# A change to a kernel

A Trainium2 kernel in raw Bass. Each change is traced through the code before it is run; then its result is given, and at the end why.

## The inputs

From the reference program:

~~~python
D_MODEL = 1024
BATCH = 1
SEQ = 256
DEPTH = 2
DEC_BATCH = 8
DEC_SEQ = 1
PAST_LEN = 2048
PAGE_SIZE = 128
MIX_DIM = 2 * D_MODEL
RWKV_DIM = MIX_DIM // 2
RWKV_HEAD = 64
RWKV_HEADS = RWKV_DIM // RWKV_HEAD
DECAY_LORA = 64
AAA_LORA = 64
GATE_LORA = 160
RWKV_PROJ = 3 * RWKV_DIM + DECAY_LORA + AAA_LORA + GATE_LORA
RWKV_GN_EPS = 64e-5
SC_DIM = MIX_DIM // 4
SC_WIDTH = 3
SC_PROJ = 3 * SC_DIM
SSM_DIM = MIX_DIM // 4
SSM_HEADDIM = 64
SSM_HEADS = SSM_DIM // SSM_HEADDIM
SSM_GROUPS = 2
SSM_STATE = 128
SSM_CONV = 4
SSM_CONV_DIM = SSM_DIM + 2 * SSM_GROUPS * SSM_STATE
SSM_PROJ = SSM_DIM + SSM_CONV_DIM + SSM_HEADS
SSD_CHUNK = 128
IN_COLS = RWKV_PROJ + SC_PROJ + SSM_PROJ
D_FF = 2816
NORM_EPS = 1e-6
kernel_name = 'hymba_rwkv7_shortconv_mamba2_macaron_step'
~~~

The reference program's inputs, by name, type and shape:

~~~text
x_prompt: float32 [1, 256, 1024]
x_sample: float32 [8, 1, 1024]
state_rwkv_shift: float32 [2, 8, 3360]
state_rwkv_wkv: float32 [2, 8, 16, 64, 64]
state_sc_buf: float32 [2, 8, 2, 512]
state_ssm_conv: float32 [2, 8, 3, 1024]
state_ssm: float32 [2, 8, 8, 64, 128]
norm_ffn1: float32 [2, 1024]
ffn1_w_in: float32 [2, 1024, 5632]
ffn1_w_out: float32 [2, 2816, 1024]
norm_mix: float32 [2, 1024]
w_in: float32 [2, 1024, 6440]
rwkv_mu: float32 [2, 3360]
rwkv_w0: float32 [2, 1024]
rwkv_w2: float32 [2, 64, 1024]
rwkv_a0: float32 [2, 1024]
rwkv_a2: float32 [2, 64, 1024]
rwkv_g2: float32 [2, 160, 1024]
rwkv_k_k: float32 [2, 1024]
rwkv_k_a: float32 [2, 1024]
rwkv_r_k: float32 [2, 16, 64]
rwkv_ln_w: float32 [2, 1024]
rwkv_ln_b: float32 [2, 1024]
sc_conv_w: float32 [2, 3, 512]
sc_norm: float32 [2, 512]
ssm_conv_w: float32 [2, 4, 1024]
ssm_conv_b: float32 [2, 1024]
ssm_dt_bias: float32 [2, 8]
ssm_A_log: float32 [2, 8]
ssm_D: float32 [2, 8]
ssm_norm: float32 [2, 512]
w_out: float32 [2, 2048, 1024]
norm_ffn2: float32 [2, 1024]
ffn2_w_in: float32 [2, 1024, 5632]
ffn2_w_out: float32 [2, 2816, 1024]
norm_final: float32 [1024]
~~~

## The kernel

This version passes the check below. Parts that the changes do not touch are left out, as marked.

~~~python
from contextlib import ExitStack
import numpy as np
import concourse.bass as bass
from concourse import mybir
F32 = mybir.dt.float32
F32R = mybir.dt.float32r
ALU = mybir.AluOpType
ACT = mybir.ActivationFunctionType
AX = mybir.AxisListType
P = 128
D = 1024
T = 256
NS = 8
N = T + NS
# ... lines 15 to 19 left out
RT = 8
RWKV_PROJ = 3 * D + 64 + 64 + 160
XT = 27
SC = 512
ST = SC // P
# ... lines 25 to 27 left out
MT = 2 * KT
# ... lines 29 to 37 left out
ROWS_B = (("sc_conv_w", 12), ("sc_norm", 4), ("ssm_conv_w", 32), ("ssm_conv_b", 8), ("ssm_norm", 4))
# ... lines 39 to 63 left out
    at, where = 0, {}
# ... lines 65 to 73 left out
class Part:
    def __init__(self, program):
        self.program = program
        self.slot = next(program, None)
    def go(self, slot):
        while self.slot is not None and self.slot <= slot:
            self.slot = next(self.program, None)
    def finish(self):
        while self.slot is not None:
            self.slot = next(self.program, None)
class Stage:
# ... lines 85 to 92 left out
    def s(self, name):
        if name not in self.named:
            self.named[name] = self.sem(name)
        return self.named[name]
    def sb(self, name, shape, dt=F32):
        return self.ctx.enter_context(self.nc.sbuf_tensor(f"{self.tag}_{name}", shape, dt))
# ... lines 99 to 109 left out
class Stream:
    RING = 4
    def __init__(self, st, kp, pieces, halves, raw_ring=4, on_dve=None, buffers=None):
# ... lines 113 to 125 left out
        for n, h in enumerate(halves):
            self.last[h[0]] = n
        for p, dmas in enumerate(pieces):
# ... lines 129 to 171 left out
class Env:
    def const(self, name):
        at, n = CONST_WHERE[name]
        return self.cst[:, at:at + n]
    def col(self, name, i=0, n=1):
        return self.cols[:, COL[name] + i:COL[name] + i + n]
class Norm:
    def __init__(self, st, env, tag, gain, bank, h_hi, h_lo, rs, sq, rt, x_ready=None):
        self.env, self.gain, self.bank, self.x_ready = env, gain, bank, x_ready
# ... lines 181 to 197 left out
    def dve_fold(self, dve):
        dve.wait_ge(self.squared, 1)
        for i, w in enumerate((4, 2, 1)):
# ... lines 201 to 236 left out
class Ffn:
    def __init__(self, st, env, tag, ws, base, norm, place, bank_free, following=None, side=None, mean_after=1):
        self.env, self.ws, self.base, self.norm, self.bank_free = env, ws, base, norm, bank_free
        self.following, self.side, self.mean_after = following, side, mean_after
        at = 0
        self.buf = {}
        for name, shape, dt in FFN_BUFFERS:
            self.buf[name] = place(f"{tag}_{name}", at, shape, dt)
# ... lines 245 to 249 left out
    def pool(self, pool):
        for n in range(self.base, self.base + FFN_OUT):
            if not self.ws.on_dve[n]:
                self.ws.split_lo(pool, n)
    def act(self, act):
        ws, base, buf = self.ws, self.base, self.buf
# ... lines 256 to 264 left out
        for m in range(FT):
            ws.split_hi(act, base + 2 * m + 4)
            silu(m)
            ws.split_hi(act, base + 2 * m + 5)
# ... lines 269 to 273 left out
        for i, n in enumerate(range(FFN_IN, FFN_OUT)):
            ws.split_hi(act, base + n + 4)
# ... lines 276 to 280 left out
    def dve(self, dve):
        ws, base, buf, env, rs = self.ws, self.base, self.buf, self.env, self.norm.rs
        sg, hid, gn, pr, g_hi, g_lo = (buf[k] for k in ("silu_gate", "inner", "gate_normed", "out_scaled", "hid_hi", "hid_lo"))
        dve.wait_ge(self.norm.inverted, 1)
        def gate(m):
            dve.wait_ge(ws.used, base + 2 * m + 1)
# ... lines 287 to 289 left out
        def hidden(m):
            dve.wait_ge(self.silu_done, m + 1)
            dve.wait_ge(ws.used, base + 2 * m + 2)
# ... lines 293 to 299 left out
        for m in range(FT):
            gate(m)
            hidden(m)
            ws.split_lo(dve, base + 2 * m + 5)
# ... lines 304 to 308 left out
        for mt in range(KT):
            n = base + FFN_IN + 6 * (mt // 2) + 4 + mt % 2
# ... lines 311 to 330 left out
    def pe(self, pe):
        ws, base, env, norm = self.ws, self.base, self.env, self.norm
        g_hi, g_lo = self.buf["hid_hi"], self.buf["hid_lo"]
        for n in range(FFN_IN):
# ... lines 335 to 339 left out
            ws.product(pe, base + n, env.ps[:, n % 4, 0:N], norm.h_hi, norm.h_lo, ready=norm.pe_ready(pe) if n == 0 else None)
# ... lines 341 to 344 left out
        for n in range(FFN_IN, FFN_OUT):
# ... lines 346 to 356 left out
            ws.product(pe, base + n, env.ps[:, mt % 4, 0:N], g_hi[:, k0:k0 + kn], g_lo[:, k0:k0 + kn], start=part == 0, stop=part == 2)
class Vectors:
    def __init__(self, st, env, layer, d, place, at):
        self.env = env
        sem = lambda name: st.sem(f"vec_{name}")
        self.rows = place("vector_rows", at, [P, 2, P])
        self.shift = place("shift_rows", at + 1024, [NS, XT * P])
        self.scb = place("sc_rows", at + 14848, [2 * NS, SC])
        self.conv = place("conv_rows", at + 16896, [3 * NS, D])
# ... lines 366 to 382 left out
        for i, name in enumerate(("ssm_dt_bias", "ssm_A_log", "ssm_D")):
# ... lines 384 to 395 left out
    def pe(self, pe):
        env, ps = self.env, self.env.ps
# ... lines 398 to 404 left out
        for m in range(ST):
# ... lines 406 to 411 left out
    def dve(self, dve):
        env, ps = self.env, self.env.ps
# ... lines 414 to 417 left out
        dve.tensor_copy(env.scb[:], ps[:, 4, 256:320].rearrange("p (m j) -> p m j", m=ST)).then_inc(self.copied, 1)
# ... lines 419 to 421 left out
        dve.tensor_scalar(env.omu[:], env.col("rwkv_mu", 0, XT), -1.0, 1.0, ALU.mult, ALU.add).then_inc(self.derived, 1)
        dve.tensor_scalar(env.oka[:], env.col("rwkv_k_a", 0, RT), -1.0, 1.0, ALU.mult, ALU.add).then_inc(self.derived, 1)
        mu = env.col("rwkv_mu", 0, XT).unsqueeze(2).to_broadcast([P, XT, NS])
# ... lines 425 to 428 left out
def load_stage(nc, env, d):
    with Stage(nc, "load") as st:
# ... lines 431 to 436 left out
        with nc.Block() as block:
# ... lines 438 to 445 left out
            def _(pool):
                for i, v in enumerate((NORM_EPS, GN_EPS, 1.0)):
# ... lines 448 to 467 left out
def final_stage(nc, env, d):
    with Stage(nc, "fin") as st:
        sq, rt, rs = st.sb("fin_sq", [P, KT, N]), st.sb("fin_root", [P, N]), st.sb("fin_rs", [P, N])
        gain = env.gains[:, DEPTH * KT:]
        yp, ys = st.sb("y_rows", [P, 2, D]), st.sb("y_sample_rows", [NS, D])
# ... lines 473 to 475 left out
        ps = env.ps
        with nc.Block() as block:
            @block.sync
            def _(sp):
                sp.wait_ge(copied, KT)
                sp.dma_start(d["y_prompt"][0].rearrange("(a p) f -> p a f", p=P), yp[:]).then_inc(stored, 16)
                sp.dma_start(d["y_sample"].rearrange("b a f -> (b a) f"), ys[:]).then_inc(stored, 16)
# ... lines 483 to 504 left out
            def _(dve):
# ... lines 506 to 511 left out
                for k in range(KT):
# ... lines 513 to 515 left out
                    dve.tensor_copy(ys[:, k * P:(k + 1) * P], ps[0:NS, b + 2, 0:P]).then_inc(copied, 1)
# ... lines 517 to 539 left out
def front_stage(nc, env, mix, layer, d):
    with Stage(nc, f"front{layer}") as st:
        s, ps, at = st.s, env.ps, mix.place
        ident, mean, head = env.const("ident"), env.const("mean"), env.const("head")
        neg = env.const("neg")
        half = (slice(0, HS), slice(HS, P))
        A, B, CB, DB, EB = 3, 4, 5, 6, 7
        wi = d["w_in"][layer].rearrange("(k p) c -> p k c", p=P)
        SC0, Z0 = RWKV_PROJ, RWKV_PROJ + SC_PROJ
        X0 = Z0 + 512
        pieces, halves = ffn_pieces(d["ffn1_w_in"], d["ffn1_w_out"], layer, 0)
        base, ffn_count = len(halves), len(pieces)
        halves, tiles = halves + [(ffn_count, 0, 40, KT)], [("tail", 26)]
        pieces.append([((KT, 0, 32), wi[:, :, RWKV_PROJ - 32:RWKV_PROJ]), ((KT, 32, 8), wi[:, :, IN_COLS - 8:IN_COLS])])
        for kind, c0, first, count in (("xbc", X0, 0, 8), ("rwkv", 24 * P, 24, 2), ("z", Z0, 0, 4), ("x", SC0 + 1024, 0, 4),
                                       ("c", SC0 + 512, 0, 4), ("b", SC0, 0, 4), ("rwkv", 8 * P, 8, 8), ("rwkv", 0, 0, 8),
                                       ("rwkv", 16 * P, 16, 8)):
            for i in range(0, count, 2):
                halves += [(len(pieces), off * P, P, KT) for off in range(2)]
                tiles += [(kind, first + i), (kind, first + i + 1)]
# ... lines 560 to 566 stand in the diff
        cum, one_row = at("cum", 7264, [8, T]), at("one_row", 8320, [8, T])
        ctmp = at("c_gate", 9376, [P, 2, N])
        xbc = at("xbc", 12288, [P, 8, 3 + N])
        z, bg = at("z", 20832, [P, 4, N]), at("b_gate", 25056, [P, 4, N])
        hst = at("sample_state", 29280, [P, 4, NS, P])
        outer = at("outer", 45664, [P, NS, P])
        xa = at("xbc_conv", 49760, [P, 8, N])
        u = at("gated", 58208, [P, ST, 2 + N])
        seg, score = at("segments", 62464, [P, 2, 384]), at("scores", 65536, [P, 2, 384])
        sc_rows, cv_rows = at("sc_new_rows", 62464, [18, SC]), at("conv_new_rows", 64512, [27, D])
        root = at("root", 68608, [P, 2, N])
        btok = at("b_tok", 70720, [P, 2, 2, P])
        tok = at("tok_cum_dt", 72768, [P, 4, 8])
        lastc, dend = at("cum_last", 72896, [P, 8]), at("decay_end", 72928, [P, 2, 8])
        das = at("dt_sample", 72992, [8, 2 * NS])
        spread, xs_dt = at("spread", 73056, [P, 4, 2 * NS]), at("sample_xdt", 73312, [P, 4, NS])
        scn, cvn = at("sc_new", 73440, [P, ST, 18]), at("conv_new", 73728, [P, 8, 27])
        sc_root = at("sc_root", 76640, [P, N])
        sq, ym, acc, ctap = xa[:, 4:8], mix.ys[:, 4:8], mix.ys[:, 0:4], scn
        last = mix.last
        prev = st.sb("prev", [P, 2, 1 + N])
        wa2, g2, g2b = at("w2_a2", 0, [P, D]), at("g2", 4096, [P, D]), at("g2_tail", 8192, [32, D])
        nrm = at("kk_norm", 20736, [P, RT, N])
        fac, rk = at("key_factor", 63104, [P, 2, N]), at("r_k", 65216, [P, 2, N])
        lnb = at("ln_bias", 67328, [P, 1])
        r, k, v = mix.xs[:, 0:8], mix.xs[:, 8:16], mix.xs[:, 16:24]
        h_hi, h_lo = st.sb("h_hi", [P, KT, N], F32R), st.sb("h_lo", [P, KT, N], F32R)
        rs = st.sb("norm_rs", [P, N])
        norm1 = Norm(st, env, "ffn1", lambda k: env.gains[:, layer * KT + k:layer * KT + k + 1], EB, h_hi, h_lo,
                     at("ffn1_rs", 75904, [P, N]), at("ffn1_squares", 23232, [P, KT, N]), at("ffn1_root", 31680, [P, N]))
        vec = Vectors(st, env, layer, d, at, 54912)
        norm2 = Norm(st, env, "mix", lambda k: env.col("norm_mix", k), A, h_hi, h_lo, rs, xa, ctmp[:, 0])
        ffn = Ffn(st, env, "ffn1", ws, 0, norm1, at, None, following=norm2, side=vec, mean_after=2)
        norm2.x_ready = ffn.x_added
        zeroed, evicted, kept, last_in = st.sem("zeroed"), st.sem("evicted"), st.sem("kept"), st.sem("last_in")
        shifted, samples = st.sem("shifted"), st.sem("samples_shifted")
        hs_in = d["state_ssm"][layer].rearrange("b (m h) p n -> m (h p) b n", h=2)
        hs_out = d["s_ssm"][layer].rearrange("b (m h) p n -> m (h p) b n", h=2)
        with nc.Block() as block:
# ... lines 606 to 638 left out
            def _(pool):
# ... lines 640 to 644 left out
                ws.split_lo(pool, base)
                ws.split_lo(pool, base + 2)
# ... lines 647 to 671 left out
                for n in range(H):
                    if n >= 4 and not ws.on_dve[base + n]:
                        ws.split_lo(pool, base + n)
# ... lines 675 to 677 left out
            def _(act):
                def gates(p):
# ... lines 680 to 682 left out
                    act.wait_ge(s("lora_ps"), 3 * p + 1)
                    act.activation(mix.cum[:, p, :, 1:C + 1], ps[:, A, 0:T].rearrange("p (c t) -> p c t", c=NCH),
                                   ACT.Sigmoid, bias=env.col("rwkv_w0", p)).then_inc(s("gate_in"), 1)
                    act.activation(mix.sws[:, p], ps[:, A, T:N], ACT.Sigmoid,
                                   bias=env.col("rwkv_w0", p)).then_inc(s("lora_read"), 1)
                    act.wait_ge(s("lora_ps"), 3 * p + 2)
                    act.activation(mix.nb[:, p], ps[:, DB, 0:N], ACT.Sigmoid,
                                   bias=env.col("rwkv_a0", p)).then_inc(s("lora_read"), 1)
                    act.wait_ge(s("lora_ps"), 3 * p + 3)
                    act.activation(mix.g[:, p], ps[:, EB, 0:N], ACT.Copy).then_inc(s("lora_read"), 1)
                def side(act):
# ... lines 694 to 698 left out
                    for slot in range(2, 12):
                        yield slot
                        if slot < 10:
                            i = slot - 2
                            act.wait_ge(evicted, i + 2)
                            act.activation(xa[:, i, 0:T], xbc[:, i, 0:T], ACT.Copy, scale=env.col("ssm_conv_w", i)).then_inc(s("tap0"), 1)
                        if slot >= 4:
                            i = slot - 4
                            act.wait_ge(s("xconv"), 3 * (i + 1))
                            act.activation(xa[:, i, 0:T], xa[:, i, 0:T], ACT.Silu,
                                           bias=env.col("ssm_conv_b", i)).then_inc(s("xa_done"), 1)
                        if slot == 9:
# ... lines 711 to 727 left out
                    act.wait_ge(samples, 1)
# ... lines 729 to 743 left out
                    for m in range(4):
# ... lines 745 to 749 left out
                        for b in range(NS):
                            act.activation(outer[:, b], ps[:, B + b // 4, (b % 4) * P:(b % 4 + 1) * P], ACT.Copy,
# ... lines 752 to 760 left out
                    act.activation(sq, acc, ACT.Square).then_inc(s("sc_sq"), 1)
                    yield 36
                    act.wait_ge(s("y_gated"), 1)
                    act.wait_ge(s("sc_ms"), 1)
                    act.activation(sq, ym, ACT.Square).then_inc(s("ssm_sq"), 1)
                    yield 37
                    act.wait_ge(s("new_ps"), 1)
                    act.activation(sc_rows[:], ps[0:18, A, :], ACT.Copy).then_inc(s("rows_done"), 1)
                    for a in range(2):
                        act.activation(cv_rows[:, a * 512:(a + 1) * 512], ps[0:27, DB + a, :], ACT.Copy).then_inc(s("rows_done"), 1)
                    for a in range(2):
                        yield 37 + a
                        act.wait_ge(s("kk_done"), a + 1)
                        act.activation(nrm[:, 4 * a:4 * a + 4], mix.kkn[:, 4 * a:4 * a + 4], ACT.Square).then_inc(s("kk_sq"), 1)
                    yield 39
                    act.wait_ge(s("rows_done"), 3)
                    act.dma_start(d["p_sc"][layer, 0], sc_rows[0:2, :]).then_inc(s("rows_stored"), 16)
# ... lines 778 to 786 stand in the diff
                            act.activation(nrm[:], nrm[:], ACT.Ln, scale=LN_SCALE).then_inc(s("norm_ln"), 1)
                            act.activation(sc_root[:], sc_root[:], ACT.Ln).then_inc(s("norm_ln"), 1)
                            act.activation(root[:], root[:], ACT.Ln).then_inc(s("norm_ln"), 1)
                            act.wait_ge(s("norm_ln"), 3)
                            act.activation(nrm[:], nrm[:], ACT.Exp, scale=-0.5, bias=lnb[:, 0:1]).then_inc(s("norm_inv"), 1)
# ... lines 792 to 802 stand in the diff
                ws.split_hi(act, 0)
                ws.split_hi(act, 1)
                norm1.act_square(act)
                ws.split_hi(act, 2)
                ws.split_hi(act, 3)
                norm1.act_root(act)
                ffn.act(act)
                norm2.act_square(act)
                norm2.act_root(act)
                act.wait_ge(zeroed, 6)
                more = Part(side(act))
                for n, (kind, m) in enumerate(tiles):
                    more.go(n)
                    ws.split_hi(act, base + n + 4)
                    if kind in ("rwkv", "tail"):
                        q, w = order.index(m), P if kind == "rwkv" else 32
# ... lines 819 to 824 left out
            def _(dve):
                def shift(m):
                    q, w = order.index(m), P if m < XT - 1 else 32
                    dve.wait_ge(kept, q + 1)
                    dve.scalar_tensor_tensor(out=mix.xs[0:w, m, 0:T], in0=prev[0:w, q % 2, 0:T],
                                             scalar=env.col("rwkv_mu", m)[0:w], in1=mix.xs[0:w, m, 0:T],
                                             op0=ALU.mult, op1=ALU.add).then_inc(shifted, 1)
                def shift_samples(m, count):
# ... lines 833 to 835 left out
                    dve.tensor_tensor(mix.xs[:, m:m + count, T:N], mix.xs[:, m:m + count, T:N], env.shift[:, m:m + count],
                                      ALU.add).then_inc(samples, 1)
                def evict(n, kind, m):
                    bank = ps[:, n % 3, 0:N]
                    dve.wait_ge(ws.used, base + n + 1)
# ... lines 841 to 866 left out
                def sample_out(m):
                    dve.wait_ge(s("smp_c"), 2 * m + 2)
                    dve.tensor_reduce(ym[:, m, T:N], outer[:], AX.X, ALU.add).then_inc(s("smp_sum"), 1)
                    dve.wait_ge(s("smp_sum"), m + 1)
                    dve.scalar_tensor_tensor(out=ym[:, m, T:N], in0=xa[:, m, T:N], scalar=env.dcol[:, m:m + 1],
                                             in1=ym[:, m, T:N], op0=ALU.mult, op1=ALU.add).then_inc(s("smp"), 1)
                def side(dve):
# ... lines 874 to 880 left out
                    for i in range(8):
# ... lines 882 to 884 left out
                        done = conv_prompt(dve, s("xconv"), xa[:, i, 0:T], xbc[:, i], lambda j: env.col("ssm_conv_w", 8 * j + i),
# ... lines 886 to 897 left out
                    n = conv_sample(dve, s("smp_conv"), xa[:, :, T:N], outer[:, 0, 0:8 * NS].rearrange("p (m b) -> p m b", b=NS),
                                    [cv[:, :, :, j] for j in range(3)] + [xbc[:, :, 3 + T:3 + N]],
                                    lambda j: env.col("ssm_conv_w", 8 * j, 8))
                    dve.wait_ge(s("smp_conv"), n)
                    dve.tensor_tensor(xa[:, :, T:N], xa[:, :, T:N], env.col("ssm_conv_b", 0, 8).unsqueeze(2).to_broadcast([P, 8, NS]),
# ... lines 903 to 906 left out
                    for c in range(2):
                        dve.tensor_tensor(xdt[:, c], ps[:, B + c, :].rearrange("p (h e) -> p h e", h=8),
# ... lines 909 to 935 left out
                    for m in range(4):
                        dve.scalar_tensor_tensor(out=ym[:, m, 0:T], in0=xa[:, m, 0:T], scalar=env.dcol[:, m:m + 1],
                                                 in1=ps[:, B + m // 2, (m % 2) * T:(m % 2) * T + T], op0=ALU.mult,
# ... lines 939 to 945 left out
                    for i in range(4):
# ... lines 947 to 951 left out
                        dve.wait_ge(s("u_done"), ST)
                        done = conv_prompt(dve, s("uconv"), acc[:, i, 0:T], u[:, i], lambda j: env.col("sc_conv_w", 4 * j + i), 3, done)
                    for m in range(4):
# ... lines 955 to 958 left out
                        if m == 0:
                            scb = env.scb[:].rearrange("p m (b j) -> p m b j", j=2)
                            n = conv_sample(dve, s("smp_sc"), acc[:, :, T:N], scn[:, :, 0:NS], [scb[:, :, :, 0], scb[:, :, :, 1], u[:, :, 2 + T:2 + N]],
                                            lambda j: env.col("sc_conv_w", 4 * j, 4))
                        if m == 1:
# ... lines 964 to 966 left out
                            dve.tensor_tensor(acc, acc, bg[:], ALU.mult).then_inc(s("sc_gated"), 1)
# ... lines 968 to 978 left out
                    dve.tensor_scalar(sc_root[:], ps[:, EB, 0:N], D / SC, NORM_EPS, ALU.mult, ALU.add).then_inc(s("sc_read"), 1)
# ... lines 980 to 982 left out
                    dve.tensor_tensor(ym, ym, z[:], ALU.mult).then_inc(s("y_gated"), 1)
                    for a in range(2):
                        yield 36 + a
                        dve.wait_ge(s("y_gated"), 1)
                        dve.wait_ge(samples, 2)
                        c = slice(4 * a, 4 * a + 4)
                        dve.tensor_tensor(mix.kkn[:, c], k[:, c], env.col("rwkv_k_k", 4 * a, 4).unsqueeze(2).to_broadcast([P, 4, N]),
                                          ALU.mult).then_inc(s("kk_done"), 1)
                    yield 38
                    for g in range(2):
                        dve.wait_ge(s("ssm_ms"), g + 1)
                        dve.tensor_scalar(root[:, g], ps[:, B + g, 0:N], D / 256, NORM_EPS, ALU.mult, ALU.add).then_inc(s("ssm_read"), 1)
                    def cumulate(p):
                        if p == 0:
                            dve.wait_ge(s("rows_stored"), 64)
                        dve.wait_ge(s("lora_read"), 3 * (p + 1))
                        dve.wait_ge(s("gate_in"), p + 1)
                        dve.tensor_tensor_scan(mix.cum[:, p].rearrange("p c t -> p (c t)"), env.const("scan"),
                                               mix.cum[:, p].rearrange("p c t -> p (c t)"), 0.0, ALU.mult,
                                               ALU.add).then_inc(s("cum_sum"), 1)
                        if p >= 2:
                            dve.wait_ge(s("k_done"), p - 1)
                        dve.tensor_scalar(fac[:, p % 2], mix.nb[:, p], env.col("rwkv_k_a", p), env.oka[:, p:p + 1],
                                          ALU.mult, ALU.add).then_inc(s("fac_done"), 1)
                        dve.wait_ge(s("fac_done"), p + 1)
                        dve.tensor_tensor(k[:, p], k[:, p], fac[:, p % 2], ALU.mult).then_inc(s("k_done"), 1)
                    def weigh_bonus(p):
                        if p >= 2:
                            dve.wait_ge(s("bonus_ps"), p - 1)
                        dve.wait_ge(s("k_done"), p + 1)
                        if p == 0:
                            dve.wait_ge(samples, 3)
                        dve.scalar_tensor_tensor(out=rk[:, p % 2], in0=r[:, p], scalar=env.col("rwkv_r_k", p), in1=k[:, p],
                                                 op0=ALU.mult, op1=ALU.mult).then_inc(s("rk_done"), 1)
                    def normed_keys(a):
                        c = slice(4 * a, 4 * a + 4)
                        dve.wait_ge(s("norm_inv"), 1)
                        dve.tensor_tensor(mix.kkn[:, c], mix.kkn[:, c], nrm[:, c], ALU.mult).then_inc(s("kkn_done"), 1)
                    def minus_b(a):
                        c = slice(4 * a, 4 * a + 4)
                        dve.wait_ge(s("fac_done"), c.stop)
                        dve.wait_ge(s("kkn_done"), a + 1)
                        dve.scalar_tensor_tensor(out=mix.nb[:, c], in0=mix.kkn[:, c], scalar=-1.0, in1=mix.nb[:, c], op0=ALU.mult,
                                                 op1=ALU.mult).then_inc(s("nb_done"), 1)
                    for slot in range(40, 52):
                        yield slot
                        if slot < 44:
# ... lines 1030 to 1063 stand in the diff
                norm1.dve_fold(dve)
                ws.split_lo(dve, 1)
                ws.split_lo(dve, 3)
                norm1.dve_invert(dve)
                ffn.dve(dve)
                norm2.dve_fold(dve)
                norm2.dve_invert(dve)
                dve.wait_ge(norm2.inverted, 1)
                dve.wait_ge(zeroed, 6)
                dve.wait_ge(vec.derived, 4)
                more = Part(side(dve))
                for n, (kind, m) in enumerate(tiles + [("end", 0)]):
                    if n < H:
                        evict(n, kind, m)
                    if n and tiles[n - 1][0] in ("rwkv", "tail"):
                        before = tiles[n - 1][1]
# ... lines 1080 to 1084 left out
                    if n + 3 < H and ws.on_dve[base + n + 3]:
                        ws.split_lo(dve, base + n + 3)
# ... lines 1087 to 1089 left out
            def _(pe):
# ... lines 1091 to 1096 left out
                def side(pe):
# ... lines 1098 to 1104 left out
                    for c in range(2):
                        for m in range(4):
                            mm = pe.transpose(ps[:, B + c, m * P:(m + 1) * P], xa[:, m, c * P:(c + 1) * P], ident)
# ... lines 1108 to 1119 left out
                    for j in range(5):
# ... lines 1121 to 1133 left out
                        for h in (2 * j - 2, 2 * j - 1):
# ... lines 1135 to 1139 left out
                            y = ps[half[h % 2], B + h // 4, (h // 2 % 2) * T:(h // 2 % 2) * T + T]
# ... lines 1141 to 1150 left out
                    for g in range(2):
# ... lines 1152 to 1157 left out
                        for h in range(2):
                            mm = row_broadcast(B + h, g, 0, h)
# ... lines 1160 to 1178 left out
                    for i in range(ST):
                        mm = pe.matmul(ps[:, EB, 0:N], mean, sq[:, i], start=i == 0, stop=i == ST - 1)
                    mm.then_inc(s("sc_ms"), 1)
                    yield 36
                    pe.wait_ge(s("new_in"), 7)
                    pe.wait_ge(s("smp_c"), 8)
                    pe.wait_ge(s("sc_read"), 1)
                    for i in range(ST):
                        pe.transpose(ps[0:18, A, i * P:(i + 1) * P], scn[:, i], ident)
                    for i in range(8):
                        mm = pe.transpose(ps[0:27, DB + i // 4, (i % 4) * P:(i % 4 + 1) * P], cvn[:, i], ident)
                    mm.then_inc(s("new_ps"), 1)
                    yield 37
                    pe.wait_ge(s("ssm_sq"), 1)
                    pe.wait_ge(s("outer_in"), 4 * NS)
                    for g in range(2):
                        for i in range(2):
                            mm = pe.matmul(ps[:, B + g, 0:N], mean, sq[:, 2 * g + i], start=i == 0, stop=i == 1)
# ... lines 1197 to 1204 stand in the diff
                                pe.wait_ge(s("lr_done"), 3)
                            else:
                                pe.wait_ge(s("lora_read"), 3 * p)
                            pe.matmul(ps[:, A, 0:N], wa2[0:64, c], mix.xs[0:64, 24], start=True, stop=True).then_inc(s("lora_ps"), 1)
                            pe.matmul(ps[:, DB, 0:N], wa2[64:P, c], mix.xs[64:P, 24], start=True, stop=True).then_inc(s("lora_ps"), 1)
                            pe.matmul(ps[:, EB, 0:N], g2[:, c], mix.xs[:, 25], start=True, stop=False)
                            pe.matmul(ps[:, EB, 0:N], g2b[:, c], mix.xs[0:32, 26], start=False, stop=True).then_inc(s("lora_ps"), 1)
                        if slot < 43:
                            for p in (2 * slot - 78, 2 * slot - 77):
                                pe.wait_ge(s("kk_sq"), p // 4 + 1)
                                if p == 0:
                                    pe.wait_ge(s("ssm_read"), 2)
# ... lines 1217 to 1224 stand in the diff
                            if p >= 2:
                                pe.wait_ge(s("bonus_done"), p - 1)
                            pe.matmul(ps[:, B + p % 2, 0:N], head, rk[:, p % 2], start=True, stop=True).then_inc(s("bonus_ps"), 1)
                ffn.pe(pe)
                more = Part(side(pe))
                for n in range(H):
                    if n >= 3:
                        pe.wait_ge(evicted, n - 2)
                    else:
                        pe.wait_ge(ffn.x_added, n + 5)
                    if n == 3:
                        pe.wait_ge(s("dt_in"), 1)
                    ws.product(pe, base + n, ps[0:halves[base + n][2], n % 3, 0:N], h_hi, h_lo,
                               ready=norm2.pe_ready(pe) if n == 0 else None)
                    if n == 1:
# ... lines 1240 to 1244 left out
def mix_stages(nc, env, layer, d):
    mix = Mix()
    with ExitStack() as ctx:
        aligned = lambda a: (a + 31) // 32 * 32
        xs_at = aligned(nc.sbuf_base)
        mix.xs = ctx.enter_context(nc.sbuf_tensor(f"xs_{layer}", [P, XT, N], F32))
        ys_at = aligned(nc.sbuf_base)
        mix.ys = ctx.enter_context(nc.sbuf_tensor(f"y_short_{layer}", [P, MT - RT, N], F32))
        def rounded(name, address, first):
            return nc.alloc_sbuf_tensor_at(f"{name}_{layer}", [P, RT, N], F32R, offset=address + 4 * N * first)
        mix.short_hi, mix.short_lo = rounded("short_hi", xs_at, 8), rounded("short_lo", ys_at, 0)
        mix.y_hi, mix.y_lo = rounded("y_hi", xs_at, 16), rounded("y_lo", xs_at, 0)
        with ExitStack() as zone:
            base = aligned(nc.sbuf_base)
            zone.enter_context(nc.sbuf_tensor(f"zone_{layer}", [P, ZONE // 4], F32))
            def place(name, offset, shape, dt=F32):
                return nc.alloc_sbuf_tensor_at(f"{name}_{layer}", shape, dt, offset=base + offset)
            mix.place = place
            mix.kkn = place("kk_normed", 12288, [P, RT, N])
            mix.cum = place("cum_decay", 29184, [P, RT, NCH, C + 1])
            mix.sws = place("decay_gate_sample", 37504, [P, RT, NS])
            mix.nb = place("minus_b", 37760, [P, RT, N])
            mix.g = place("gate", 46208, [P, RT, N])
            mix.bonus = place("bonus", 54656, [P, RT, N])
            mix.last = place("last_rows", 77696, [P, XT, 9])
            mix.pq0, mix.bk0 = place("first_decays", 8192, [P, 2, NCH, C + 1]), place("first_b_k", 70720, [P, 2, T])
            mix.ar0, mix.vecs = place("first_a_r", 74592, [P, 2, T]), place("sample_vecs", 72768, [P, RT, 5, NS])
            front_stage(nc, env, mix, layer, d)
            back_stage(nc, env, mix, layer, d)
def back_stage(nc, env, mix, layer, d):
    LV, V = len(LEVELS), 5
    KK, DEC, MB, KEY, REC = range(V)
    with Stage(nc, f"back{layer}") as st:
        s, ps, at = st.s, env.ps, mix.place
        base2 = (nc.sbuf_base + 31) // 32 * 32
        def over(name, offset, shape, dt=F32):
            return nc.alloc_sbuf_tensor_at(f"{name}_{layer}", shape, dt, offset=base2 + offset)
        pq = st.sb("decays", [P, 2, 2, NCH, C + 1])
        ar = st.sb("a_r", [P, 4, 2, T])
        bk = st.sb("b_k", [P, 2, 2, T])
        cend = st.sb("chunk_decay", [P, RT, NCH])
        tok = st.sb("tok", [P, 3, 3, 2, P])
        gm = st.sb("products", [P, 3, 4, 4, C])
        lev = st.sb("n_levels", [P, 2, 4, C])
        x = st.sb("inverse", [P, 2, 4, C])
        xt = st.sb("inverse_t", [P, 3, 4, C])
        t1 = st.sb("n_x", [P, 4, C])
        rw = st.sb("gv_a", [P, 2, 4, 2, C])
        uw = st.sb("u_w", [P, 4, 2, C])
        carry = st.sb("carry", [P, NCH, C])
# ... lines 1295 to 1300 stand in the diff
            return mix.bk0 if p == 0 else bk[:, p % 2]
        def a_r(p):
            return mix.ar0 if p == 0 else ar[:, p % 4]
        rows = st.sb("sample_rows", [P, V, NS, HS])
        prod, outer = st.sb("prod", [P, NS, HS]), st.sb("outer", [P, 2, NS, HS])
        sav = st.sb("sample_sa", [P, NS])
        state, fin = st.sb("sample_wkv", [P, 2, NS, HS]), st.sb("final_state", [C, 2, P])
        r, k, v = mix.xs[:, 0:8], mix.xs[:, 8:16], mix.xs[:, 16:24]
        ident, cau, eye2 = env.const("ident"), env.const("cau2"), env.const("eye2")
        first, levels = env.const("first"), env.const("levels")
        half = (slice(0, C), slice(C, P))
        sin = d["state_rwkv_wkv"][layer].rearrange("b (m h) i j -> m (h i) b j", h=2)
        sout = d["s_wkv"][layer].rearrange("b (m h) i j -> m (h i) b j", h=2)
        fout = d["p_wkv"][layer, 0].rearrange("(m h) i j -> m i h j", h=2)
        STEPS = 8
# ... lines 1316 to 1332 left out
        ws = Stream(st, KT, pieces, halves, raw_ring=3, buffers=(
            [at(f"out_raw{i}", o, [P, KT, 2 * P]) for i, o in enumerate((12288, 37760, 29184))],
            [at(f"out_hi{i}", o, [P, KT, P], F32R) for i, o in enumerate((0, 4096, 8192, 20736))],
            [at(f"out_lo{i}", o, [P, KT, P], F32R) for i, o in enumerate((24832, 63104, 67200, 71296))]))
# ... lines 1337 to 1339 left out
        norm3 = Norm(st, env, "ffn2", lambda k: env.col("norm_ffn2", k), 7, over("ffn2_h_hi", 54912, [P, KT, N], F32R),
# ... lines 1341 to 1345 left out
        with nc.Block() as block:
# ... lines 1347 to 1381 left out
            def _(pool):
# ... lines 1383 to 1409 left out
                def short_split_lo(q):
                    pool.wait_ge(s("short_hi"), q + 1)
                    c = slice(2 * q, 2 * q + 2)
                    pool.tensor_tensor(short_lo[:, c], mix.ys[:, c], short_hi[:, c].bitcast(F32), ALU.subtract).then_inc(s("short_lo"), 1)
# ... lines 1414 to 1447 left out
            def _(act):
                def decays(p):
                    if p >= 3:
                        act.wait_ge(s("weighed"), 4 * (p - 2))
                    for i, sign in enumerate((-DECAY, DECAY)):
# ... lines 1453 to 1478 left out
                    act.wait_ge(s("st_ps"), n + 1)
                    act.activation(state_at[:, c], ps[:, EB + c % 2, G0 + c // 2 * C:G0 + c // 2 * C + C], ACT.Copy,
                                   scale=cend[:, p, c:c + 1]).then_inc(s("st_in"), 1)
                def y_copy(p):
                    act.wait_ge(s("y_ps"), p + 1)
                    act.activation(r[:, p, 0:T].rearrange("p (c o t) -> p c o t", c=2, o=2),
                                   ps[:, EB:EB + 2, Y0:Y0 + P].rearrange("p o (c t) -> p c o t", c=2), ACT.Copy).then_inc(s("y_in"), 1)
                def final_copy(p):
                    act.wait_ge(s("fin_ps"), p + 1)
                    if p >= 2:
                        act.wait_ge(s(f"fin{p % 2}_stored"), 16 * (p // 2))
                    act.activation(fin[:, p % 2], ps[0:C, EB, 0:P], ACT.Copy).then_inc(s("fin_in"), 1)
                    act.wait_ge(s("fin_in"), p + 1)
                    act.dma_start(fout[p], fin[:, p % 2].rearrange("i (h j) -> i h j", h=2)).then_inc(s(f"fin{p % 2}_stored"), 16)
                def short_split_hi(q):
# ... lines 1494 to 1499 stand in the diff
                    if p == 0:
                        act.wait_ge(s("key_row_used"), 1)
                    act.activation(v[:, p], dev[:, p], ACT.Square).then_inc(s("dev_sq"), 1)
                def variance(p):
                    act.wait_ge(s("var_ps"), p + 1)
                    act.activation(v[:, p], ps[:, WB, 0:N], ACT.Copy).then_inc(s("var_in"), 1)
                def inverse_roots(first_pair, end, batch):
                    c = slice(first_pair, end)
                    act.wait_ge(s("var_ln"), batch)
                    act.activation(rstd[:, c], v[:, c], ACT.Exp, scale=-0.5).then_inc(s("rstd"), 1)
                def y_split_hi(p):
                    act.wait_ge(s("y_out"), p + 1)
                    act.activation(y_hi[:, p], r[:, p], ACT.Copy).then_inc(s("y_hi"), 1)
                def shift_rows(i):
                    w = min(4, XT - 4 * i) * P
# ... lines 1515 to 1518 left out
                def shift_store(i):
                    c = slice(512 * i, min(512 * i + 512, RWKV_PROJ))
# ... lines 1521 to 1638 left out
            def _(dve):
# ... lines 1640 to 1701 left out
                def gated(p):
                    dve.wait_ge(s("dev_done"), p + 1)
                    dve.wait_ge(s("bonus_gated"), p + 1)
                    dve.scalar_tensor_tensor(out=mix.g[:, p], in0=dev[:, p], scalar=env.col("rwkv_ln_w", p), in1=mix.g[:, p],
                                             op0=ALU.mult, op1=ALU.mult).then_inc(s("dev_gated"), 1)
                def normed(p):
# ... lines 1708 to 1712 left out
                    dve.tensor_tensor(r[:, p], mix.g[:, p], mix.bonus[:, p], ALU.add).then_inc(s("y_out"), 1)
# ... lines 1714 to 1716 left out
                for g in range(RT + 2):
# ... lines 1718 to 1729 left out
                        update(l, 1)
                        step(l, 1)
                        step(l, 2)
                        update(l, 2)
                    if p >= 0:
                        centre(p)
                    if 0 <= l < RT:
                        step(l, 3)
                        step(l, 4)
                        update(l, 3)
                    if p >= 0:
                        gated(p)
                    if g < RT:
                        start(g)
                    if g < 4:
# ... lines 1745 to 1750 stand in the diff
                        step(l, 6)
                        step(l, 7)
                    if g == RT - 1:
                        ws.split_lo(dve, 1)
                    if g == RT:
                        normed(0)
                        normed(1)
                ws.split_lo(dve, 5)
                for p in range(2, EARLY):
                    normed(p)
                y_split_lo(0)
                y_split_lo(1)
                centre(RT - 1)
                gated(RT - 1)
                for p in range(2, EARLY):
# ... lines 1766 to 1787 left out
            def _(pe):
                def turn(p, part):
                    pe.wait_ge(s("masked"), 2 * p + 1 + part)
                    src = [b_k(p)[:, 0], b_k(p)[:, 1]] if part == 0 else [v[:, p], a_r(p)[:, 0]]
                    for i, x0 in enumerate(src):
# ... lines 1793 to 1796 left out
                def gram(p):
# ... lines 1798 to 1800 left out
                    for cp in range(2):
                        for a in range(2):
                            at = (2 * cp + a) * 2 * C
                            for o in range(2):
                                c = slice((2 * cp + o) * C, (2 * cp + o + 1) * C)
# ... lines 1806 to 2048 left out
def trunk(nc, d):
    with ExitStack() as ctx:
        def sb(name, shape, dt=F32):
            return ctx.enter_context(nc.sbuf_tensor(name, shape, dt))
        env = Env()
        env.cst = sb("cst", [P, sum(n for _, n in CONST_WHERE.values())])
        env.x = sb("x", [P, KT, N])
        env.eps = sb("eps", [P, 3])
        env.cols = sb("cols", [P, NCOLS])
        env.omu = sb("one_minus_mu", [P, XT])
        env.oka = sb("one_minus_ka", [P, RT])
        env.shift = sb("shift_state", [P, XT, NS])
        env.scb = sb("sc_state", [P, ST, 2 * NS])
        env.conv = sb("conv_state", [P, 8, 3 * NS])
        env.heads = sb("ssm_heads", [8, 5])
        env.dcol = sb("ssm_d", [P, 4])
        env.gains = sb("gains", [P, (DEPTH + 1) * KT])
        env.ps = ctx.enter_context(nc.psum_tensor("ps", [P, 8, 512], F32))
# ... lines 2067 to 2088 left out
~~~

## The check

Each version is built for the chip and then run in the instruction-level simulator with its race detector on. The run must end, and the outputs must be finite and agree with the reference within bounds. A version can fail by a data race, a semaphore race, a deadlock, NaN or inf, wrong values, a read of memory that it has not written, or a refusal by the build. The simulator fills memory that was never written with NaN and refuses most reads of bytes that still belong to an earlier tile.

## Change 1, to the kernel above

~~~diff
--- before.py
+++ after.py
@@ -560,7 +560,8 @@
                 pieces.append([((KT, 0, 2 * P), wi[:, :, c0 + i * P:c0 + (i + 2) * P])])
         H = len(tiles)
         ws = Stream(st, KT, pieces, halves, raw_ring=3, on_dve={0, *range(1, len(halves), 2),
-                                                                    *range(base + 4, base + 14, 2), *range(base + 48, base + H, 2)})
+                                                                    *range(base + 4, base + 14, 2), *range(base + 26, base + 39, 2),
+                                                                    *range(base + 48, base + H, 2)})
         order = [m for kind, m in tiles if kind in ("rwkv", "tail")]
         xdt = at("xdt", 0, [P, 2, 8, HS])
         dt, dv, da = at("dt", 4096, [8, N]), at("dt_abs", 5152, [8, N]), at("dt_a", 6208, [8, N])
@@ -778,9 +779,9 @@
                     act.dma_start(d["s_sc"][layer].rearrange("b j f -> (b j) f"), sc_rows[2:18, :]).then_inc(s("rows_stored"), 16)
                     act.dma_start(d["p_conv"][layer, 0], cv_rows[0:3, :]).then_inc(s("rows_stored"), 16)
                     act.dma_start(d["s_conv"][layer].rearrange("b j f -> (b j) f"), cv_rows[3:27, :]).then_inc(s("rows_stored"), 16)
-                    for p in range(RT):
-                        yield 40 + p
-                        if p == 4:
+                    for p, slot in enumerate((40, 41, 42, 43, 44, 45, 48, 49)):
+                        yield slot
+                        if p == 5:
                             act.wait_ge(s("norm_max"), RT)
                             act.wait_ge(s("ssm_read"), 2)
                             act.wait_ge(s("ln_bias"), 1)
@@ -792,11 +793,11 @@
                             act.activation(sc_root[:], sc_root[:], ACT.Exp, scale=-0.5).then_inc(s("norm_inv"), 1)
                             act.activation(root[:], root[:], ACT.Exp, scale=-0.5).then_inc(s("norm_inv"), 1)
                         gates(p)
-                    yield 48
-                    act.wait_ge(s("cum_sum"), RT)
-                    act.wait_ge(s("lora_ps"), 3 * RT)
+                    yield 49
+                    act.wait_ge(s("cum_sum"), 1)
                     for i, sign in enumerate((-DECAY, DECAY)):
                         act.activation(mix.pq0[:, i], mix.cum[:, 0], ACT.Exp, scale=sign).then_inc(s("first_pq"), 1)
+                    act.wait_ge(s("lora_read"), 3 * RT)
                     act.activation(mix.vecs[:, :, 1], mix.sws[:], ACT.Exp, scale=-DECAY).then_inc(s("vecs"), 1)
                 for k1 in range(KT):
                     norm1.act_hi(act, k1)
@@ -1030,34 +1031,25 @@
                             for p in (2 * slot - 80, 2 * slot - 79):
                                 dve.wait_ge(s("norm_ps"), p + 1)
                                 dve.tensor_scalar(nrm[:, p], ps[:, B + p % 2, 0:N], 1e-24, None, ALU.max).then_inc(s("norm_max"), 1)
-                        if slot >= 44:
-                            p = slot - 44
-                            dve.wait_ge(s("bonus_ps"), p + 1)
-                            dve.wait_ge(samples, 4 + p)
-                            dve.tensor_tensor(mix.bonus[:, p], v[:, p], ps[:, B + p % 2, 0:N], ALU.mult).then_inc(s("bonus_done"), 1)
-                        if 41 <= slot < 49:
+                        if slot in (45, 47, 50, 51):
+                            for p in {45: (0, 1), 47: (2, 3), 50: (4, 5), 51: (6, 7)}[slot]:
+                                dve.wait_ge(s("bonus_ps"), p + 1)
+                                dve.wait_ge(samples, 4 + p)
+                                dve.tensor_tensor(mix.bonus[:, p], v[:, p], ps[:, B + p % 2, 0:N], ALU.mult).then_inc(s("bonus_done"), 1)
+                        if 41 <= slot < 46:
                             cumulate(slot - 41)
-                        if slot == 43:
-                            weigh_bonus(0)
-                            weigh_bonus(1)
-                        if 44 <= slot < 50:
-                            weigh_bonus(slot - 42)
-                        if slot == 46:
+                        if slot in (47, 49, 50):
+                            cumulate({47: 5, 49: 6, 50: 7}[slot])
+                        if slot in (43, 45, 48, 50):
+                            for p in {43: (0, 1), 45: (2, 3), 48: (4, 5), 50: (6, 7)}[slot]:
+                                weigh_bonus(p)
+                        if slot == 48:
                             normed_keys(0)
                             minus_b(0)
-                        if slot == 47:
+                        if slot == 49:
                             normed_keys(1)
-                        if slot == 48:
-                            dve.wait_ge(s("norm_inv"), 3)
-                            for i in range(ST):
-                                dve.scalar_tensor_tensor(out=acc[:, i], in0=acc[:, i], scalar=env.col("sc_norm", i), in1=sc_root[:],
-                                                         op0=ALU.mult, op1=ALU.mult).then_inc(s("sc_scaled"), 1)
-                        if slot == 49:
+                        if slot == 50:
                             minus_b(1)
-                        if slot == 50:
-                            for m in range(4):
-                                dve.scalar_tensor_tensor(out=ym[:, m], in0=ym[:, m], scalar=env.col("ssm_norm", m), in1=root[:, m // 2],
-                                                         op0=ALU.mult, op1=ALU.mult).then_inc(s("ssm_scaled"), 1)
                 for k1 in range(KT):
                     norm1.dve_lo(dve, k1)
                 ws.split_lo(dve, 0)
@@ -1197,8 +1189,9 @@
                         mm.then_inc(s("ssm_ms"), 1)
                     for slot in range(39, 51):
                         yield slot
-                        if slot < 47:
-                            p, c = slot - 39, slice((slot - 39) * P, (slot - 38) * P)
+                        if slot < 45 or 47 <= slot < 49:
+                            p = slot - 39 if slot < 45 else slot - 41
+                            c = slice(p * P, (p + 1) * P)
                             if p == 0:
                                 pe.wait_ge(s("rows_done"), 3)
                                 pe.wait_ge(s("lora_in"), 64)
@@ -1217,8 +1210,7 @@
                                 if p >= 2:
                                     pe.wait_ge(s("norm_max"), p - 1)
                                 pe.matmul(ps[:, B + p % 2, 0:N], head, nrm[:, p], start=True, stop=True).then_inc(s("norm_ps"), 1)
-                        else:
-                            p = slot - 43
+                        for p in {44: (0, 1), 46: (2, 3), 49: (4, 5), 50: (6, 7)}.get(slot, ()):
                             pe.wait_ge(s("rk_done"), p + 1)
                             if p == 0:
                                 pe.wait_ge(s("norm_max"), RT)
@@ -1295,6 +1287,7 @@
         read = st.sb("read_out", [P, NCH, C])
         state_at = st.sb("states", [P, NCH, C])
         vecs, last = mix.vecs, mix.last
+        root, sc_root = at("ssm_root_back", 68608, [P, 2, N]), at("sc_root_back", 76640, [P, N])
         sh_rows = at("shift_new_rows", 0, [9, 4, SC])
         SHIFT_BANK = (5, 6, 7, 6, 7, 6, 7)
         def b_k(p):
@@ -1494,6 +1487,7 @@
                     c = slice(2 * q, 2 * q + 2)
                     if q == 0:
                         act.wait_ge(s("weighed"), 4 * (RT - 1))
+                        act.wait_ge(s("short_scaled"), 2 * ST)
                     act.activation(short_hi[:, c], mix.ys[:, c], ACT.Copy).then_inc(s("short_hi"), 1)
                 def square(p):
                     act.wait_ge(s("dev_done"), p + 1)
@@ -1745,6 +1739,13 @@
                         for m in (2 * g, 2 * g + 1):
                             dve.scalar_tensor_tensor(out=mix.bonus[:, m], in0=mix.bonus[:, m], scalar=env.col("rwkv_ln_b", m),
                                                      in1=mix.g[:, m], op0=ALU.add, op1=ALU.mult).then_inc(s("bonus_gated"), 1)
+                    if g == 0:
+                        for i in range(ST):
+                            dve.scalar_tensor_tensor(out=mix.ys[:, i], in0=mix.ys[:, i], scalar=env.col("sc_norm", i), in1=sc_root[:],
+                                                     op0=ALU.mult, op1=ALU.mult).then_inc(s("short_scaled"), 1)
+                        for m in range(4):
+                            dve.scalar_tensor_tensor(out=mix.ys[:, 4 + m], in0=mix.ys[:, 4 + m], scalar=env.col("ssm_norm", m),
+                                                     in1=root[:, m // 2], op0=ALU.mult, op1=ALU.mult).then_inc(s("short_scaled"), 1)
                     if 0 <= l < RT:
                         step(l, 5)
                         update(l, 4)
~~~

### Trace

1. The hunks, in order.
 - `on_dve` gains `range(base + 26, base + 39, 2)`, which moves seven lo splits.
 - ACT: `gates(p)` moves to slots 40..45, 48, 49; the Ln/Exp batch goes from p 4 to p 5. The tail waits `cum_sum` 1 in place of RT, drops `lora_ps` 3*RT, and adds `lora_read` 3*RT before `vecs`.
 - DVE: bonus, `cumulate`, `weigh_bonus`, `normed_keys` and `minus_b` get new slots. Both scalings (`sc_scaled`, `ssm_scaled`) leave the front, along with the wait `norm_inv` 3.
 - PE: lora p 0..5 at slots 39..44, p 6, 7 at 47, 48; bonus pairs at 44, 46, 49, 50, banks 4 and 5.
 - Back stage: `root` and `sc_root` at 68608 and 76640, new sem `short_scaled`, a wait for 2*ST on ACT, eight DVE instructions at g == 0.

2. Splits. The tiles are 1+8+2+4+4+4+4+8+8+8 = 51, so H = 51. The added offsets are 26, 28, ..., 38. DVE issues them by `if n + 3 < H and ws.on_dve[base + n + 3]` at n = 23, 25, ..., 35; pool skips them by `not ws.on_dve[base + n]`. Each split has one owner. Could DVE's side work at n block product n+3? Product n+4 already needed `evicted` n+1, which follows side n. The new demand is that DVE's split of n+3 for these odd n ends before product n+3. A side n that waited for PE work four slots ahead would close a cycle; the printed one at 38 waits for earlier PE work. The rest of slots 23..35, and Stream's counters, are left out.

3. ACT and PE on lora. PE lora p waits `lora_read` 3p; ACT `gates(p)` waits `lora_ps` 3p+1..3p+3. Trips: PE 39 p0, ACT 40 p0, PE 40 p1; PE 44 p5 needs gates(4) of slot 44, which needs PE 43; PE 47 p6 needs gates(5) of 45; ACT 48 gates(6); PE 48 p7 needs gates(6); ACT 49 gates(7). No cycle. The batch at ACT 45 waits `norm_max` 8, given by DVE 40..43.

4. DVE `cumulate`: p0..4 at 41..45, p5 at 47 (gates 45), p6 at 49 (gates 48), p7 at 50 (gates 49). `k_done` p-1 is its own earlier count. All eight appear once. `minus_b(0)` at 48 wants `fac_done` 4 (slot 44) and `norm_inv` 1 (ACT 45); `minus_b(1)` at 50 wants `fac_done` 8, from `cumulate(7)` printed above it in the slot, and `kkn_done` 2 from slot 49.

5. Bonus chain, by hand.
 - DVE 43: rk 0, 1 (`k_done` 2; cumulate(1) was slot 42).
 - PE 44: bonus_ps 0, 1.
 - DVE 45: bonus 0, 1, then rk 2, 3 (`bonus_ps` 1, 2; `k_done` 4).
 - PE 46: ps 2, 3 (`rk_done` 4, `bonus_done` 1, 2).
 - DVE 47: bonus 2, 3. DVE 48: rk 4, 5 (`bonus_ps` 3, 4; `k_done` 6 from 47).
 - PE 49: ps 4, 5 (`rk_done` 6, `bonus_done` 4).
 - DVE 50: bonus 4, 5, cumulate(7), rk 6, 7 (`bonus_ps` 5, 6; `k_done` 8).
 - PE 50: ps 6, 7 (`rk_done` 8, `bonus_done` 5, 6). DVE 51: bonus 6, 7.
 Pairs cover 0..7 once.

6. PE 50 now needs DVE 50, where formerly PE slot s needed DVE s-1. If PE ran its side before product 50, `evict(50)` would wait for ever. The place of `more.go` is left out, but the unchanged PE slot 40 has p = 2 waiting `norm_max` 1, which DVE gives only in slot 40, after `evict(40)`. Hence PE's side must follow its product, and the same order serves slot 50.

7. Rings and banks. Bank B + p % 2 is rewritten only after `bonus_done` p-1, meaning bonus p-2 has been read; p 0 waits `norm_max` RT. The Trainium skill on PSUM asks for guarding by bank and quadrant, and these waits do it. `rk[:, p % 2]` waits `bonus_ps` p-1; `fac` is consumed by `k_done`. v: rwkv 16+p is tile 43+p, shifted at n = 44+p. Slot 45 uses p 1 (n 45), slot 47 p 3 (n 47), slot 50 p 5, slot 51 p 7 (n 51), each with `samples` 4+p.

8. ACT tail. `pq0` lies at 8192..10272 and `g2b` at 8192..12288. Does dropping `lora_ps` 3*RT let ACT overwrite weights in use? `gates(7)` stands just before on ACT and waits `lora_ps` 3*7+3 = 24, the same value. `cum[:, 0]` is final at `cum_sum` 1, and scans of other p touch other rows. `sws` is written by ACT with `lora_read`, whose total is 24, so the wait for 24 covers same-engine completion. `vecs` (72768..74048) covers `spread`, `scn` and `cvn`; ACT has already waited `new_ps` and `y_gated`. Covered.

9. Moved scaling, bytes. `root` is 68608..70720, `sc_root` 76640..77696: same offsets, shape, dtype and `mix.place` as in the front, with new tensor names, unique per layer. ACT writes them by Exp in slot 45. Of the front writers nearby, `rk` ends 67328, `bk0` is 70720..72768, `ar0` ends 76640, `last` starts 77696; none of these touches them. The back stage already takes `mix.bk0` and `cum` from the front across the block end under per-stage semaphores, so the same boundary orders the new reads.

10. Back writers over `root`: `out_lo2` is 67200..71296. Its piece has to come through raw buffers at 12288 (`kkn`), 37760 (`nb`) or 29184 (`cum`), whose pairs live until the last pair is `weighed`, and it also covers part of `bk0`. The scaling is at g == 0, early in DVE's queue. The exact load waits are left out; the shared bytes put them late. Other placements of 1316..1345 are partly left out.

11. `short_scaled`: 4 + 4 = 8 increments, wait 2*ST = 8. Short hi q == 0 waits it before reading `mix.ys`; pool's lo waits `short_hi` and follows transitively, and writes `short_lo` over `ys` only then. No wait precedes the g == 0 scalings, but they read only front results, each instruction touching its own row. All operands are SBUF fp32 starting at partition 0, legal for VectorE. `env.cols` still holds this layer (`rwkv_ln_b` is read beside it). No cycle: DVE waits for nothing new.

12. Weighing. Counts, slots and rings close. The riskiest new access is `root` read in the back stage inside `out_lo2`'s bytes, closed by its place at g == 0 before the `nb` and `kkn` bytes can be freed for raw loads. An unseen wait on `sc_scaled` or `ssm_scaled`, or an unseen slot demand for the moved splits, remains as residue. The forecast is a pass.

Verdict before the run: it passes the check (chance of passing: 80 in 100).

### Result

The version read memory that it had not written, or went out of bounds.

~~~text
RuntimeError: Attempt to read data for sbuf tensor sc_root_back_0_6040 (id: 119) accessed memory that's potentially conflicting with
  - sc_root_0_186 (line 1253, 
~~~

## Trying a fix

The message refuses a read of `sc_root_back_0_6040`; its cut list of conflicts begins with `sc_root_0_186`. By the hunk counts, line 1253 is the `return nc.alloc_sbuf_tensor_at` inside `place`. The front writes the inverse root through `at("sc_root", 76640, [P, N])`. The change's line in `back_stage` places a second tensor on those bytes, which nobody writes, and the first g == 0 scaling reads it. Equal offset and shape do not pass ownership; `mix.bk0` crosses the stages as one handle. `root` against `ssm_root_back` at 68608 is the same slip, four instructions later. A repair that keeps the scaling in the back must let the back read the tensors that the front wrote. Storing both front handles on `mix` does so without a copy and leaves the scaling in the back.

~~~diff
--- before.py
+++ after.py
@@ -576,5 +576,5 @@
         seg, score = at("segments", 62464, [P, 2, 384]), at("scores", 65536, [P, 2, 384])
         sc_rows, cv_rows = at("sc_new_rows", 62464, [18, SC]), at("conv_new_rows", 64512, [27, D])
-        root = at("root", 68608, [P, 2, N])
+        root = mix.root = at("root", 68608, [P, 2, N])
         btok = at("b_tok", 70720, [P, 2, 2, P])
         tok = at("tok_cum_dt", 72768, [P, 4, 8])
@@ -583,5 +583,5 @@
         spread, xs_dt = at("spread", 73056, [P, 4, 2 * NS]), at("sample_xdt", 73312, [P, 4, NS])
         scn, cvn = at("sc_new", 73440, [P, ST, 18]), at("conv_new", 73728, [P, 8, 27])
-        sc_root = at("sc_root", 76640, [P, N])
+        sc_root = mix.sc_root = at("sc_root", 76640, [P, N])
         sq, ym, acc, ctap = xa[:, 4:8], mix.ys[:, 4:8], mix.ys[:, 0:4], scn
         last = mix.last
@@ -1288,5 +1288,5 @@
         state_at = st.sb("states", [P, NCH, C])
         vecs, last = mix.vecs, mix.last
-        root, sc_root = at("ssm_root_back", 68608, [P, 2, N]), at("sc_root_back", 76640, [P, N])
+        root, sc_root = mix.root, mix.sc_root
         sh_rows = at("shift_new_rows", 0, [9, 4, SC])
         SHIFT_BANK = (5, 6, 7, 6, 7, 6, 7)
~~~

Both scalings now read the handles that the Exp batch wrote, so the refused alias is gone for `root` and `sc_root` alike. No address, semaphore count or space total changes. The printed late placements leave 68608..70720 and 76640..77696 alone. What remains is a fault the first one hid: an early writer in a left-out back line, the order of `out_lo2` after the read of `root`, or a left-out wait on the removed scaling semaphores. A pass is likelier. Chance of passing: 84 in 100.

The patched version passed the check.

The pass confirms that the front's handles, read in `back_stage`, satisfy the simulator. They address the same bytes, so the program does the same as before: the patch quiets the check and gives up nothing of the change. The patched version was not run on a chip. The edit for `root` was not tested alone. The forecast is wrong that the printed late placements do not touch 68608..70720: `out_lo2` covers 67200..71296. The lines that order its writes after the read of `root` are left out.

## Why change 1 failed

The deciding rule comes from the check: most reads of bytes that still belong to one tensor are refused when they go through another. Before the change both scalings stood in the front and read the values through the handles that wrote them.

On a chip the failing version would read the same address, `base + offset` from the same `place`, and find the value that ACT wrote. By the code only the checker objects.

The trace in hindsight. Step 9 had all the facts but took the match of the bytes as enough: "same offsets, shape, dtype and `mix.place` as in the front, with new tensor names, unique per layer". It checked who writes the bytes, but not under which name, although the check refuses most reads of bytes still belonging to an earlier tile.

Its comparison speaks for the order of the accesses, but not for the second name. `mix.bk0` and `mix.cum` are allocated once in `mix_stages`, and both stages use that one handle. The printed line `vecs, last = mix.vecs, mix.last`, just above the added one, shows the form that carries data across the stages, and the patched version follows it.

Step 11 repeated the error in "they read only front results", and step 12 looked for the risk on `root` in later overwriting by `out_lo2`.

Two other statements are wrong, though neither bears on this fault. Step 2 says that product n+4 needed `evicted` n+1, but by `pe.wait_ge(evicted, n - 2)` product n+4 waits for the count n+2, and it is that count which follows side n. Step 6 says "formerly PE slot s needed DVE s-1", but the old PE slot 43 (p = 0) waited `rk_done` 1 and `norm_max` RT, both given by DVE in slot 43, and step 6 itself names the same-slot wait at 40.

To carry over. When a read goes through a second tensor allocated at a fixed offset over an earlier one, check that the bytes are written under the new name before its first read. Matching bytes do not carry the data over for this simulator; a shared handle does.
